# A change to a kernel

A Trainium2 kernel in Tile for eight cores. Each change is traced through the code before it is run; then its result is given, and at the end why.

## The inputs

From the reference program:

~~~python
D_MODEL = 1024
BATCH = 1
SEQ = 256
DEPTH = 2
N_A_LAYERS = DEPTH // 2
N_B_LAYERS = DEPTH - N_A_LAYERS
CONV_WIDTH = 3
FFN_HIDDEN = -(-8 * D_MODEL // (3 * 256)) * 256
N_HEADS = 16
N_KV_GROUPS = 4
HEADS_PER_GROUP = N_HEADS // N_KV_GROUPS
HEAD_DIM = 64
L_CMP = 32
D_CMP = 16
L_SLC = 64
N_SEL = 16
WINDOW = 512
CMP_HIDDEN = 256
Q_BLOCK = 64
N_KV_SETS = 6
RMS_EPS = 1e-5
NEG_INF = -1e30
FORCE_BONUS = 1e4
kernel_name = "yoco_shortconv_nsa_hybrid"
_drawn_inputs = setup_float32
def setup_float32(seed: int = 0) -> dict:
    key = jax.random.key(0)
    ks = jax.random.split(key, 24)
    def w(k, shape, fan_in):
        return jax.random.normal(k, shape, jnp.float32) * (fan_in ** -0.5)
    def gain(k, shape):
        return 1.0 + 0.02 * jax.random.normal(k, shape, jnp.float32)
    D, F = D_MODEL, FFN_HIDDEN
    kv_w = N_KV_GROUPS * HEAD_DIM
    qg_w = N_HEADS * HEAD_DIM + 3 * N_HEADS
    return {
        "x": jax.random.normal(ks[0], (BATCH, SEQ, D), jnp.float32),
        "a_norm": gain(ks[1], (N_A_LAYERS, D)),
        "a_w_in": w(ks[2], (N_A_LAYERS, D, 3 * D), D),
        "a_conv": w(ks[3], (N_A_LAYERS, CONV_WIDTH, D), CONV_WIDTH),
        "a_w_out": w(ks[4], (N_A_LAYERS, D, D), D),
        "kv_norm": gain(ks[5], (D,)),
        "w_kv": w(ks[6], (D, N_KV_SETS * kv_w), D),
        "cmp_pe_k": 0.02 * jax.random.normal(ks[7], (L_CMP, HEAD_DIM), jnp.float32),
        "cmp_w1_k": w(ks[8], (L_CMP * HEAD_DIM, CMP_HIDDEN), L_CMP * HEAD_DIM),
        "cmp_w2_k": w(ks[9], (CMP_HIDDEN, HEAD_DIM), CMP_HIDDEN),
        "cmp_pe_v": 0.02 * jax.random.normal(ks[10], (L_CMP, HEAD_DIM), jnp.float32),
        "cmp_w1_v": w(ks[11], (L_CMP * HEAD_DIM, CMP_HIDDEN), L_CMP * HEAD_DIM),
        "cmp_w2_v": w(ks[12], (CMP_HIDDEN, HEAD_DIM), CMP_HIDDEN),
        "b_norm": gain(ks[13], (N_B_LAYERS, D)),
        "b_w_qg": w(ks[14], (N_B_LAYERS, D, qg_w), D),
        "b_w_o": w(ks[15], (N_B_LAYERS, N_HEADS * HEAD_DIM, D), N_HEADS * HEAD_DIM),
        "f_norm": gain(ks[16], (DEPTH, D)),
        "f_w_gu": w(ks[17], (DEPTH, D, 2 * F), D),
        "f_w_down": w(ks[18], (DEPTH, F, D), F),
        "final_norm": gain(ks[19], (D,)),
    }
def setup_float32(seed=0):
    import zlib
    import numpy as np
    out = dict(_drawn_inputs(seed))
    spreads = {}
    factors = {'kv_norm': 8.0,
     'cmp_pe_k': 26.177,
     'cmp_pe_v': 64.0,
     'b_norm': 8.0,
     'f_norm': 3.616,
     'final_norm': 8.043}
    for name, (base, spread) in spreads.items():
        noise = np.random.default_rng([zlib.crc32(name.encode()), seed]).standard_normal(out[name].shape)
        drawn = base * np.exp(spread * noise) if base else spread * noise
        out[name] = __import__('jax').numpy.asarray(drawn.astype(out[name].dtype))
    for name, factor in factors.items():
        out[name] = (out[name] * factor).astype(out[name].dtype)
    return out
def setup_inputs():
    return {k: jnp.asarray(v).astype(jnp.bfloat16) for k, v in setup_float32(0).items()}
~~~

## The kernel

This version passes the check below. Parts that the changes do not touch are left out, as marked.

~~~python
import numpy as np
import ml_dtypes
from concourse import mybir
import concourse.bass as bass
F32 = mybir.dt.float32
F16 = mybir.dt.float16
BF = mybir.dt.bfloat16
I32 = mybir.dt.int32
AF = mybir.ActivationFunctionType
ALU = mybir.AluOpType
AX = mybir.AxisListType
ALL8 = ("core_a", "core_b", "hbm")
T = 128
FH = 352
# ... lines 15 to 26 left out
def _consts(nc):
# ... lines 28 to 36 left out
    cbf = np.concatenate([mask, mask.T, cm, cmt], 1).astype(ml_dtypes.bfloat16)
    q = (np.arange(64)[:, None] % 16 == np.arange(64)[None, :] % 16).astype(np.float32)
    rv = (np.arange(128) >= 31).astype(np.float32)[:, None]
    c32 = np.concatenate([np.concatenate([q, np.zeros((64, 64))], 0), rv], 1).astype(np.float32)
# ... lines 41 to 54 left out
def kernel(tc, ins, outs):
    nc = tc.nc
    V, S, G, PE, SY = nc.vector, nc.scalar, nc.gpsimd, nc.tensor, nc.sync
    out = outs[0]
    pid = nc.sync.partition_id()
    deye, d16, did, dbf, d32, dqa, dka = _consts(nc)
    H = range(2)
    with tc.sbuf_pool(name="w", bufs=1) as wp, tc.sbuf_pool(name="wk", bufs=2) as wk, \
            tc.psum_pool(name="mm", bufs=6) as pm, tc.psum_pool(name="tp", bufs=2) as pt, \
            tc.manual_schedule():
        def mm(name="mm"):
            return pm.tile([128, 512], F32, name=name, tag="mm")
        def tp(name="tp"):
            return pt.tile([128, 1024], F16, name=name, tag="tp")
        def sb(name, shape, dt=F16):
            return wp.tile(shape, dt, name=name)
        def tmp(name, shape, dt=F32):
            return wk.tile(shape, dt, name=name, tag=name)
        def bt(ap, shape):
            return ap.unsqueeze(len(ap.shape)).to_broadcast(shape)
        flight = []
        def dep(i, on):
            tc.add_manual_dep(i.ins, on.ins.name, mybir.DependencyInfo(
                mybir.DependencyClass.Sync, mybir.DependencyReason.DATA), reason="load window")
        def load(out_, in_, gated=True, after=None):
            i = SY.dma_start(out=out_, in_=in_)
            if after is not None:
                dep(i, after)
            if gated:
                if len(flight) >= 4:
                    tc.add_manual_dep(i.ins, flight[-4].ins.name, mybir.DependencyInfo(
                        mybir.DependencyClass.Sync, mybir.DependencyReason.DATA), reason="bounded queue")
                flight.append(i)
            return i
        xt = [sb(f"xt{h}", [128, 1024], BF) for h in H]
        eyeb = sb("eyeb", [128, 128], BF)
        ga8 = sb("ga8", [8, 128], BF)
        gst = sb("gst", [7, 128], BF)
        identbf = eyeb[:]
        SY.dma_start(out=xt[0][:], in_=ins["x"][0, 0:T, :])
        S.dma_start(out=eyeb[:], in_=deye[:, :])
        S.dma_start(out=ga8[:], in_=ins["a_norm"][0].rearrange("(j p) -> j p", p=128))
        S.dma_start(out=xt[1][:], in_=ins["x"][0, T:2 * T, :])
        dumb = sb("dumb", [128, 512], BF)
# ... lines 99 to 101 left out
        onesb = sb("onesb", [128, 1], BF)
        V.memset(onesb[:], 1.0)
        kvr = sb("kvr", [128, 2, 16, 18])
        G.memset(kvr[:], 0.0)
        vt = [sb(f"vt{h}", [128, 2, 65]) for h in H]
        vc = sb("vc", [15, 65])
        for t in vt:
            G.memset(t[:, :, 64:65], 1.0)
        G.memset(vc[:, 64:65], 1.0)
        def warm(n, cols=512):
            for _ in range(n):
                d = mm("warm")
                PE.matmul(d[:, 0:cols], dumb[:, 0:128], dumb[:, 0:cols], start=True, stop=True)
        wview = ins["a_w_in"][0].rearrange("(k p) (t c) -> p k t c", p=128, t=3)
        win = [sb(f"win{t}", [128, 8, 128], BF) for t in range(3)]
        def load_win(t):
            for k in (0, 4):
                load(win[t][:, k:k + 4, :], wview[:, k:k + 4, t, bass.ds(pid * 128, 128)])
        load_win(1)
        load(gst[0:3, :], ins["a_conv"][0], False)
# ... lines 122 to 127 stand in the diff
        id16 = sb("id16", [128, 128])
        ident16 = id16[:]
        xown = sb("xown", [128, 2, 128], BF)
        load(xown[:], ins["x"][0].rearrange("(h p) c -> p h c", p=128)[:, :, bass.ds(pid * 128, 128)])
        wout = sb("wout", [128, 8, 128], BF)
# ... lines 133 to 153 stand in the diff
        kT = sb("kT", [66, 2, 256])
# ... lines 155 to 173 stand in the diff
        def load_rest(after):
            load_w1(1, after)
            for i, n in enumerate("kv"):
                load(w2[i][:], ins[f"cmp_w2_{n}"].rearrange("(k p) c -> p k c", p=128), False)
            load(wo[:], ins["b_w_o"][0].rearrange("(p j) c -> p j c", j=8))
            load_gu(1)
            load_dn(1)
            load(pmat[:, bass.ds(pid * 128, 128)], did[:, :], False)
            load(c16[:], d16[:, :])
# ... lines 183 to 202 stand in the diff
            return dg
        bu_all = [sb(f"bu_all{h}", [128, 8, T]) for h in H]
        o_all = [sb(f"o_all{h}", [128, 8, T]) for h in H]
        hg_all = [[sb(f"hg_all{i}{h}", [128, 8, T]) for h in H] for i in range(3)]
        ss_all = [[sb(f"ss_all{i}{h}", [128, 8, 1], F32) for h in H] for i in range(3)]
        p_all = [sb(f"p_all{h}", [128, 8, T]) for h in H]
        f_all = [sb(f"f_all{h}", [128, 1024]) for h in H]
        y_all = [sb(f"y_all{h}", [64, 8, 256], BF) for h in H]
        wka = sb("wka", [128, 8, 256])
        wkb = sb("wkb", [128, 8, 262])
        shared = [t[:] for t in (*bu_all, *o_all, *hg_all[0], *hg_all[1], *hg_all[2], *ss_all[0], *ss_all[1], *ss_all[2], *p_all, *f_all, *y_all, wka, wkb)]
        with tc.collective(replica_groups=[list(range(8))], shared_outs=shared, sems=len(shared)) as cc:
            sems = iter(cc.sems)
            def send(dst, src, **kw):
                s = next(sems)
                inc = cc.remote_dma_broadcast_einops(dst, src, remote_sem=s, **kw)
                cc.wait_inc(s, inc, acquire=[dst])
            AG = "R p f -> S p R f"
# ... lines 221 to 227 stand in the diff
            gA = sb("gA", [128, 8], F32)
            V.tensor_copy(out=gA[:], in_=gap[:, 0:8])
            xps = []
            for h in H:
                ps = tp("xps").bitcast(BF)
                for k in range(8):
                    PE.transpose(ps[:, k * 128:(k + 1) * 128], xt[h][:, k * 128:(k + 1) * 128], identbf)
                xps.append(ps)
# ... lines 236 to 253 stand in the diff
            cv = sb("cv", [128, 2 + 256])
            V.memset(cv[:, 0:2], 0.0)
# ... lines 256 to 268 stand in the diff
                PE.matmul(pr[:, h * T:(h + 1) * T], ones32[:], dg0[h][:], start=True, stop=True)
            r2b = sb("r2b", [128, 256], F32)
# ... lines 271 to 279 stand in the diff
                PE.matmul(pu_[:, 0:256], cvd[:, j, :], cv[:, j:j + 256], start=j == 0, stop=j == 2)
            bb = sb("bb", [128, 256], F32)
            V.tensor_mul(out=bb[:], in0=pcv[0][:, 0:256], in1=rb0[:])
            for h in H:
                bu = sb(f"bu{h}", [128, T])
                V.tensor_mul(out=bu[:], in0=pu_[:, h * T:(h + 1) * T], in1=bb[:, h * T:(h + 1) * T])
                send(bu_all[h][:], bu[:], **AGX)
            warm(3)
            hgs = [[sb(f"hg{i}{h}", [128, T]) for h in H] for i in range(3)]
# ... lines 289 to 321 stand in the diff
                V.tensor_copy(out=kvr[:, i, 0:16:2, 16], in_=ps[:, 0:8])
                V.tensor_copy(out=kvr[:, i, 0:16:2, 17], in_=ps[:, 8:16])
            KS = ((0, 128), (1, 128), (2, 96))
            def ffn(l, i, down, first=None, mid=None, last=None):
                pg, pu, act, actT = [], [], [None] * 2, [None] * 2
# ... lines 327 to 350 stand in the diff
                    for k, n in KS:
# ... lines 352 to 400 stand in the diff
                for r in range(8):
# ... lines 402 to 410 stand in the diff
                x = hg_all[1][h]
                first = None
                if 0 in js:
                    pj[h], pv[h] = mm("pj"), mm("pv")
                for j in js:
                    o, w = ((256, wka[:, :, 0:128]), (128, wka[:, :, 128:256]), (0, wkb[:, :, 0:128]), (None, None))[j]
                    for k in range(8):
                        if j < 3:
                            m_ = PE.matmul(pj[h][:, o:o + T], w[:, k, :], x[:, k, :], start=k == 0, stop=k == 7)
                        else:
                            m_ = PE.matmul(pv[h][:, 0:134], x[:, k, :], wkb[:, k, 128:262], start=k == 0, stop=k == 7)
                        first = first or m_
                return first
            r, rt, rb1 = [None] * 2, [None] * 2, [None] * 2
            dg1 = [None] * 2
            def rstd_row(h):
                pr = mm("pr")
                PE.matmul(pr[:, 0:T], ones32[:], dg1[h][:], start=True, stop=True)
# ... lines 429 to 435 stand in the diff
            def evac_kvr(h):
                n0 = 8 * h
                raw = pj[h][:, 256:384].rearrange("p (n m) -> p m n", m=16)
                rm = rb1[h][:].rearrange("p (n m) -> p m n", m=16)
                for i in range(2):
                    p = slice(64 * i, 64 * i + 64)
                    V.tensor_mul(out=kvr[0:64, i, :, n0:n0 + 8], in0=raw[p], in1=rm[p])
                S.copy(out=kvr[64:128, :, 0:15, n0:n0 + 8], in_=kvr[0:64, :, 1:16, n0:n0 + 8])
                S.copy(out=kvr[64:128, :, 15, 7 * h:7 * h + 7 + h], in_=kvr[0:64, :, 0, n0 + 1 - h:n0 + 8])
            def evac_qk(h):
                t0 = h * T
                for b in range(2):
                    V.tensor_mul(out=kT[0:64, b, t0:t0 + T], in0=pj[h][64 * b:64 * b + 64, 128:256], in1=rb1[h][64 * b:64 * b + 64, :])
                for hd in range(2):
                    V.scalar_tensor_tensor(out=qT[h][0:64, hd, :], in0=pj[h][64 * hd:64 * hd + 64, 0:128], scalar=0.125,
                                           in1=rb1[h][64 * hd:64 * hd + 64, :], op0=ALU.mult, op1=ALU.mult)
            def evac_v(h):
                gate[h] = sb(f"gate{h}", [128, 6], F32)
                S.activation(out=gate[h][:], in_=pv[h][:, 128:134], func=AF.Tanh, scale=r[h][:, 0:1])
                S.activation(out=vt[h][:, :, 0:64], in_=pv[h][:, 0:128].rearrange("p (a b) -> p a b", a=2), func=AF.Copy, scale=rt[h][:, 0:1])
            def fix_gate(h):
                V.tensor_scalar(out=gate[h][:], in0=gate[h][:], scalar1=0.5, scalar2=0.5, op0=ALU.mult, op1=ALU.add)
                if h == 0:
                    V.tensor_scalar_mul(out=gate[h][:, 0:6:3], in0=gate[h][:, 0:6:3], scalar1=c32[:, 64:65])
            def bc(ap, n):
                return ap.unsqueeze(1).to_broadcast([ap.shape[0], n, ap.shape[1]])
            nm, st, ET, po, so, pso = [None] * 2, [None] * 2, [None] * 2, [None] * 2, [None] * 2, [None] * 2
            sc = [None] * 2
            def scores(h):
                if h == 0:
                    s = mm("s")
                    for hd in range(2):
                        PE.matmul(s[:, 256 * hd:256 * hd + 256], qT[0][:, hd, :], kT[:, :, 0:T], start=hd == 0, stop=False)
                    PE.matmul(s[:].rearrange("p (u k) -> p u k", u=4), identbf, bc(mask, 4), start=False, stop=True)
                    sc[h] = [s]
                else:
                    sc[h] = []
                    for hd in range(2):
                        s = mm("s")
                        PE.matmul(s[:], qT[1][:, hd, :], kT[:, :, :], start=True, stop=False)
                        PE.matmul(s[:].rearrange("p (b k) -> p b k", b=2)[:, :, T:2 * T], identbf, bc(mask, 2), start=False, stop=True)
                        sc[h].append(s)
            def maxima(h, hd=0):
                if hd == 0:
                    nm[h] = sb(f"nm{h}", [128, 4], BF)
                n = 4 >> h
                V.tensor_reduce(out=nm[h][:, 2 * hd:2 * hd + n], in_=sc[h][hd][:].rearrange("p (u k) -> p u k", u=n), axis=AX.X, op=ALU.max, negate=True)
            def scoresT(h):
                st[h] = []
                for kt in range(h + 1):
                    s = mm("st")
                    for b in range(2):
                        PE.matmul(s[:, 256 * b:256 * b + 256], kT[:, b, kt * T:(kt + 1) * T], qT[h][:], start=b == 0, stop=False)
                    if kt == h:
                        PE.matmul(s[:].rearrange("p (u k) -> p u k", u=4), identbf, bc(maskT, 4), start=False, stop=False)
                    st[h].append(s)
            def softmax(h):
                ET[h] = sb(f"ET{h}", [128, h + 1, 512])
                for kt in range(h + 1):
                    for b in range(2):
                        for hd in range(2):
                            o = 256 * b + 128 * hd
                            PE.matmul(st[h][kt][:, o:o + T], nm[h][:, 2 * hd + b:2 * hd + b + 1].to_broadcast([128, T]), identbf, start=False, stop=b == 1 and hd == 1)
                    S.activation(out=ET[h][:, kt, :], in_=st[h][kt][:], func=AF.Exp)
            def pv_main(h):
                po[h] = mm("po")
                for hd in range(2):
                    for b in range(2):
                        o = 65 * (3 * hd + 1 + b)
                        for kt in range(h + 1):
                            PE.matmul(po[h][:, o:o + 65], ET[h][:, kt, 256 * b + 128 * hd:256 * b + 128 * hd + T], vt[kt][:, b, :],
                                      start=kt == 0, stop=kt == h)
            def weigh(h, lo, hi):
                w = tmp(f"w{lo}", [128, 2, 3])
                pov = po[h][:, 0:390].rearrange("p (a b c) -> p a b c", a=2, b=3)
                gv = gate[h][:].rearrange("p (a b) -> p a b", a=2)
                V.reciprocal(out=w[:, :, lo:hi], in_=pov[:, :, lo:hi, 64])
                if lo == 0:
                    for hd in range(2):
                        V.tensor_scalar(out=so[h][:, 0, hd, :], in0=pov[:, hd, 0, 0:64], scalar1=w[:, hd, 0:1], scalar2=gv[:, hd, 0:1], op0=ALU.mult, op1=ALU.mult)
                else:
                    V.tensor_mul(out=w[:, :, lo:hi], in0=w[:, :, lo:hi], in1=gv[:, :, lo:hi])
                    V.tensor_mul(out=so[h][:, lo:hi, :, :].rearrange("p b a d -> p a b d"), in0=pov[:, :, lo:hi, 0:64], in1=bt(w[:, :, lo:hi], [128, 2, hi - lo, 64]))
# ... lines 519 to 584 stand in the diff
                          bc(cbf[0:15, 286 + T * h:286 + T * h + T], 2), start=False, stop=False)
            for h in H:
                for hd in range(2):
                    u = 2 * h + hd
                    PE.matmul(sct[0:15, u * T:(u + 1) * T], nmc[:, u:u + 1].to_broadcast([128, 15]), identbf, start=False, stop=u == 3)
# ... lines 590 to 618 stand in the diff
                S.activation(out=sqt[:], in_=ones32[:, 0:1], func=AF.Sqrt)
            epst = sb("epst", [64, 1], F32)
# ... lines 621 to 626 stand in the diff
                sqf = tmp("sqf", [64, 256])
                ssf = tmp("ssf", [64, 1])
                S.activation(out=sqf[:], in_=pf[0:64, 0:256], func=AF.Square, accum_out=ssf[:, 0:1])
                yg = tmp("yg", [64, 256])
                V.tensor_mul(out=yg[:], in0=pf[0:64, 0:256], in1=gfin[:])
                pq = mm("pq")
                PE.matmul(pq[0:64, 0:1], c32[0:64, 0:64], ssf[:], start=True, stop=True)
                rf = tmp("rf", [64, 1])
                S.activation(out=rf[:], in_=pq[0:64, 0:1], func=AF.Sqrt, scale=1.0 / 1024, bias=epst[:, 0:1])
                V.reciprocal(out=rf[:], in_=rf[:])
                yo = sb(f"yo{h}", [64, 256], BF)
                V.tensor_scalar_mul(out=yo[:], in0=yg[:], scalar1=rf[:, 0:1])
                send(y_all[h][:], yo[:], repeat=AG)
            for h in H:
                for j in range(4):
                    eng = SY if j % 2 == 0 else S
                    eng.dma_start(out=out[0, h * T:(h + 1) * T, 256 * j:256 * j + 256].rearrange("(r q) c -> q r c", r=8),
                                  in_=y_all[h][16 * j:16 * j + 16, :, :])
~~~

## The check

Each version is built for the chip and then run in the instruction-level simulator with its race detector on. The run must end, and the outputs must be finite and agree with the reference within bounds. A version can fail by a data race, a semaphore race, a deadlock, NaN or inf, wrong values, a read of memory that it has not written, or a refusal by the build. The simulator fills memory that was never written with NaN and refuses most reads of bytes that still belong to an earlier tile. Tile gives a tile its slot at its first write; tiles of one tag take their slots in the order in which the code first writes them, while other ready work may be reordered; a deadlock over slots is found when the kernel is built.

## Change 1, to the kernel above

~~~diff
--- before.py
+++ after.py
@@ -122,6 +122,9 @@
         load(gst[3:5, :], ins["f_norm"][:, :], False)
         load(gst[5:6, :], ins["kv_norm"][:].unsqueeze(0), False)
         load(gst[6:7, :], ins["b_norm"][:, :], False)
+        pe = [sb(f"pe{i}", [16, 128], BF) for i in range(2)]
+        for i, n in enumerate("kv"):
+            load(pe[i][:], ins[f"cmp_pe_{n}"].rearrange("(a b) d -> a (b d)", b=2), False)
         load_win(2)
         load_win(0)
         c16 = sb("c16", [128, 112])
@@ -133,21 +136,18 @@
         load(wout[:], ins["a_w_out"][0].rearrange("(p j) c -> p j c", j=8))
         wgu = [sb(f"wgu{l}", [128, 8, 2, FH], BF) for l in range(2)]
         wdn = [sb(f"wdn{l}", [128, 3, 1024], BF) for l in range(2)]
-        def load_gu(l):
+        def load_gu(l, which=(0, 1, 2, 3), after=None):
             gv = ins["f_w_gu"][l].rearrange("(k p) (t c) -> p k t c", p=128, t=2)
-            for k0 in (0, 4):
-                for t in range(2):
-                    load(wgu[l][:, k0:k0 + 4, t, :], gv[:, k0:k0 + 4, t, bass.ds(pid * FH, FH)])
+            for w in which:
+                t, k0 = w // 2, 4 * (w % 2)
+                load(wgu[l][:, k0:k0 + 4, t, :], gv[:, k0:k0 + 4, t, bass.ds(pid * FH, FH)], after=after)
         def load_dn(l):
             for k in range(2):
                 load(wdn[l][:, k, :], ins["f_w_down"][l, 128 * k:128 * k + 128, :])
             load(wdn[l][0:96, 2, :], ins["f_w_down"][l, 256:352, :])
-        load_gu(0)
+        load_gu(0, (0,))
         wkvr = sb("wkvr", [128, 6, 4, 64], BF)
-        load(wkvr[:], ins["w_kv"].rearrange("p (t g d) -> p t g d", t=6, g=4))
         wqgr = sb("wqgr", [128, 1072], BF)
-        load(wqgr[:], ins["b_w_qg"][0])
-        load_dn(0)
         cbf = sb("cbf", [128, 542], BF)
         c32 = sb("c32", [128, 65], F32)
         qT = [sb(f"qT{h}", [66, 2, 128]) for h in H]
@@ -155,19 +155,21 @@
         kcT = sb("kcT", [66, 15])
         w1 = [sb(f"w1{i}", [128, 16, 256], BF) for i in range(2)]
         w2 = [sb(f"w2{i}", [128, 2, 64], BF) for i in range(2)]
-        pe = [sb(f"pe{i}", [16, 128], BF) for i in range(2)]
         wo = sb("wo", [128, 8, 128], BF)
         pmat = sb("pmat", [128, 1024])
         gfin = sb("gfin", [64, 256], BF)
         G.memset(pmat[:], 0.0)
-        for h in H:
-            load(qT[h][64:66, :, :].rearrange("p a b -> p (a b)"), dqa[:, bass.ds(pid, 1), :].rearrange("a o b -> a (o b)"), False)
-        load(kT[64:66, :, :].rearrange("p a b -> p (a b)"), dka[:, 0:512], False)
-        load(kcT[64:66, :], dka[:, 512:527], False)
-        for i, n in enumerate("kv"):
-            load(pe[i][:], ins[f"cmp_pe_{n}"].rearrange("(a b) d -> a (b d)", b=2), False)
-        load(cbf[:], dbf[:, :])
-        load(c32[:], d32[:, :], False)
+        def load_mid(after):
+            load_gu(0, (2, 3), after)
+            load(wkvr[:], ins["w_kv"].rearrange("p (t g d) -> p t g d", t=6, g=4))
+            load(wqgr[:], ins["b_w_qg"][0])
+            load_dn(0)
+            for h in H:
+                load(qT[h][64:66, :, :].rearrange("p a b -> p (a b)"), dqa[:, bass.ds(pid, 1), :].rearrange("a o b -> a (o b)"), False)
+            load(kT[64:66, :, :].rearrange("p a b -> p (a b)"), dka[:, 0:512], False)
+            load(kcT[64:66, :], dka[:, 512:527], False)
+            load(cbf[:], dbf[:, :])
+            load(c32[:], d32[:, :], False)
         def load_w1(i, after):
             for q in range(4):
                 load(w1[i][:, 4 * q:4 * q + 4, :], ins[f"cmp_w1_{'kv'[i]}"][512 * q:512 * q + 512, :].rearrange("(k p) c -> p k c", p=128), after=after)
@@ -183,20 +185,22 @@
             for j in range(4):
                 load(gfin[16 * j:16 * j + 16, :], ins["final_norm"][256 * j:256 * j + 256].unsqueeze(0).to_broadcast([16, 256]), False)
         mask, maskT = cbf[:, 0:128], cbf[:, 128:256]
-        def rsqrt16(vs, name):
-            rs = [sb(f"{name}r{i}", [128, 1], F32) for i in range(len(vs))]
-            a = [tmp(f"ra{i}", [128, 1]) for i in range(len(vs))]
-            y = [tmp(f"ry{i}", [128, 1]) for i in range(len(vs))]
-            for i, v in enumerate(vs):
-                V.tensor_scalar(out=a[i][:].bitcast(I32), in0=v.bitcast(I32), scalar1=1, scalar2=None, op0=ALU.arith_shift_right)
-            for i, v in enumerate(vs):
-                V.tensor_scalar(out=y[i][:].bitcast(I32), in0=a[i][:].bitcast(I32), scalar1=-1.0, scalar2=float(0x5f3759df), op0=ALU.mult, op1=ALU.add)
-            for c, o in ((-3.0, y), (-12.0, rs)):
-                for i, v in enumerate(vs):
-                    V.scalar_tensor_tensor(out=a[i][:], in0=y[i][:], scalar=v, in1=y[i][:], op0=ALU.mult, op1=ALU.mult)
-                for i, v in enumerate(vs):
-                    V.scalar_tensor_tensor(out=o[i][:], in0=a[i][:], scalar=c, in1=y[i][:], op0=ALU.add, op1=ALU.mult)
-            return rs
+        def rsqrt16(v, name):
+            o = sb(f"{name}r", [128, 1], F32)
+            a = sb(f"{name}a", [128, 1], F32)
+            y = sb(f"{name}y", [128, 1], F32)
+            steps = [lambda: V.tensor_scalar(out=a[:].bitcast(I32), in0=v.bitcast(I32), scalar1=1, scalar2=None, op0=ALU.arith_shift_right),
+                     lambda: V.tensor_scalar(out=y[:].bitcast(I32), in0=a[:].bitcast(I32), scalar1=-1.0, scalar2=float(0x5f3759df),
+                                             op0=ALU.mult, op1=ALU.add)]
+            for c, d in ((-3.0, y), (-12.0, o)):
+                steps.append(lambda: V.scalar_tensor_tensor(out=a[:], in0=y[:], scalar=v, in1=y[:], op0=ALU.mult, op1=ALU.mult))
+                steps.append(lambda c=c, d=d: V.scalar_tensor_tensor(out=d[:], in0=a[:], scalar=c, in1=y[:], op0=ALU.add, op1=ALU.mult))
+            return o, steps
+        def run(*lists):
+            for i in range(max(len(l) for l in lists)):
+                for l in lists:
+                    if i < len(l):
+                        l[i]()
         def spread(r, name):
             dg = tmp("dg", [128, 128])
             V.tensor_scalar(out=dg[:], in0=ident16, scalar1=r[:, 0:1], scalar2=2.0, op0=ALU.mult, op1=ALU.mult)
@@ -221,7 +225,7 @@
             AGX = dict(repeat="R (q j) t -> S (R q) j t", sizes={"j": 8})
             A2A = "R p S t -> S p R t"
             warm(6)
-            xT = sb("xT", [128, 8, 256])
+            xT = sb("xT", [128, 2, 8, T])
             ss0 = sb("ss0", [128, 2], F32)
             gap = mm("gap").bitcast(BF)
             PE.transpose(gap[:, 0:8], ga8[:], eyeb[0:8, 0:8])
@@ -236,18 +240,22 @@
             for h in H:
                 scr = tmp("scr", [128, 1024], BF)
                 S.activation(out=scr[:], in_=xt[h][:], func=AF.Square, accum_out=ss0[:, h:h + 1])
-            for h, a, n in ((0, 0, 4), (1, 0, 4), (0, 4, 4)):
-                V.tensor_mul(out=xT[:, a:a + n, h * T:(h + 1) * T], in0=xps[h][:, a * 128:(a + n) * 128].rearrange("p (k t) -> p k t", k=n),
+            gps = mm("gps").bitcast(BF)
+            PE.transpose(gps[:, 0:7], gst[0:7, :], eyeb[0:7, 0:7])
+            for h, a, n in ((0, 0, 4), (0, 4, 4), (1, 0, 4)):
+                V.tensor_mul(out=xT[:, h, a:a + n, :], in0=xps[h][:, a * 128:(a + n) * 128].rearrange("p (k t) -> p k t", k=n),
                              in1=bt(gA[:, a:a + n], [128, n, T]))
             for k in range(4, 8):
-                S.activation(out=xT[:, k, T:2 * T], in_=xps[1][:, k * 128:(k + 1) * 128], func=AF.Copy, scale=gA[:, k:k + 1])
+                S.activation(out=xT[:, 1, k, :], in_=xps[1][:, k * 128:(k + 1) * 128], func=AF.Copy, scale=gA[:, k:k + 1])
             warm(3)
             S.copy(out=ident16, in_=identbf)
             v0 = sb("v0", [128, 2], F32)
             V.tensor_scalar_add(out=v0[:], in0=ss0[:], scalar1=1024 * 1e-5)
-            r0 = rsqrt16([v0[:, 0:1], v0[:, 1:2]], "r0")
-            dg0 = [spread(r0[h], "") for h in H]
+            r0 = [rsqrt16(v0[:, h:h + 1], f"r0{h}") for h in H]
+            run(r0[0][1], r0[1][1])
+            dg0 = [spread(r0[h][0], "") for h in H]
             gT = sb("gT", [128, 7], F32)
+            V.tensor_copy(out=gT[:], in_=gps[:, 0:7])
             FG = [gT[:, 3:4], gT[:, 4:5]]
             GK, GB = gT[:, 5:6], gT[:, 6:7]
             cvd = sb("cvd", [128, 3, 128], BF)
@@ -256,13 +264,8 @@
             pcv = [mm(f"pcv{t}") for t in range(3)]
             def inproj(t):
                 for k in range(8):
-                    PE.matmul(pcv[t][:, 0:256], win[t][:, k, :], xT[:, k, :], start=k == 0, stop=k == 7)
+                    PE.matmul(pcv[t][:, 0:256], win[t][:, k, :], xT[:, :, k, :], start=k == 0, stop=k == 7)
             inproj(1)
-            gps = mm("gps").bitcast(BF)
-            PE.transpose(gps[:, 0:7], gst[0:7, :], eyeb[0:7, 0:7])
-            V.tensor_copy(out=gT[:], in_=gps[:, 0:7])
-            for j in range(3):
-                S.activation(out=cvd[:, j, :], in_=identbf, func=AF.Copy, scale=gT[:, j:j + 1])
             inproj(2)
             pr = mm("pr")
             for h in H:
@@ -271,9 +274,12 @@
             S.activation(out=r2b[:], in_=pr[:, 0:256], func=AF.Square)
             rb0 = sb("rb0", [128, 256], F32)
             S.copy(out=rb0[:], in_=pr[:, 0:256])
+            for j in range(3):
+                S.activation(out=cvd[:, j, :], in_=identbf, func=AF.Copy, scale=gT[:, j:j + 1])
             csb = sb("csb", [128, 256], F32)
             V.tensor_mul(out=csb[:], in0=pcv[1][:, 0:256], in1=r2b[:])
-            V.tensor_mul(out=cv[:, 2:258], in0=pcv[2][:, 0:256], in1=csb[:])
+            cv_ = V.tensor_mul(out=cv[:, 2:258], in0=pcv[2][:, 0:256], in1=csb[:])
+            load_gu(0, (1,), cv_)
             inproj(0)
             pu_ = mm("pconv")
             for j in range(3):
@@ -289,33 +295,39 @@
             hr = [[sb(f"hr{i}{h}", [128, T]) for h in H] for i in range(3)]
             hr[1] = hgs[1]
             ssb = [[sb(f"ssb{i}{h}", [128, 1], F32) for h in H] for i in range(3)]
-            def part_ss(i, h, src):
+            def square(src):
                 sq = tmp("sq", [128, T], BF)
                 S.activation(out=sq[:], in_=src, func=AF.Square)
+                return sq
+            def part_ss(i, h, sq):
                 pss = mm("pss")
                 PE.matmul(pss[:, 0:1], sq[:], onesb[:], start=True, stop=True)
-                V.tensor_scalar_add(out=ssb[i][h][:], in0=pss[:, 0:1], scalar1=128 * 1e-5)
+                return lambda: V.tensor_scalar_add(out=ssb[i][h][:], in0=pss[:, 0:1], scalar1=128 * 1e-5)
             def send_ss(i, h):
                 send(ss_all[i][h][:], ssb[i][h][:], repeat=AG)
             def rstd16(i, h):
-                ss = tmp("ssr", [128, 1])
-                V.reduce_sum(out=ss[:], in_=ss_all[i][h][:].rearrange("p r o -> p o r"), axis=AX.X)
-                return rsqrt16([ss[:, 0:1]], f"rs{i}{h}")[0]
-            def out_proj(i, wt, all_, res, gain, nw):
+                ss = sb(f"ss{i}{h}", [128, 1], F32)
+                r_, steps = rsqrt16(ss[:, 0:1], f"rs{i}{h}")
+                return r_, [lambda: V.reduce_sum(out=ss[:], in_=ss_all[i][h][:].rearrange("p r o -> p o r"), axis=AX.X)] + steps
+            def out_proj(i, wt, all_, res, gain, nw, then=None):
+                sq = []
                 for h in H:
                     ps = mm("pwo")
                     PE.matmul(ps[:, 0:T], *res(h), start=True, stop=False)
                     for j in range(8):
                         PE.matmul(ps[:, 0:T], wt[:, j, :], all_[h][:, j, :], start=False, stop=j == 7)
-                    S.activation(out=hgs[i][h][:], in_=ps[:, 0:T], func=AF.Copy, scale=gain)
+                    e_ = S.activation(out=hgs[i][h][:], in_=ps[:, 0:T], func=AF.Copy, scale=gain)
+                    if h == 0 and then:
+                        then(e_)
                     send(hg_all[i][h][:], hgs[i][h][:], repeat=AG)
+                    sq.append(square(ps[:, 0:T]))
                     V.tensor_copy(out=hr[i][h][:], in_=ps[:, 0:T])
                 warm(nw)
                 for h in H:
-                    part_ss(i, h, hr[i][h][:])
+                    part_ss(i, h, sq[h])()
                 for h in H:
                     send_ss(i, h)
-            out_proj(0, wout, bu_all, lambda h: (xown[:, h, :], identbf), FG[0], 4)
+            out_proj(0, wout, bu_all, lambda h: (xown[:, h, :], identbf), FG[0], 3, load_mid)
             for i in range(2):
                 ps = tp("peps").bitcast(BF)
                 PE.transpose(ps[:, 0:16], pe[i][:], eyeb[0:16, 0:16])
@@ -327,24 +339,21 @@
                 for h in H:
                     pg.append(mm("pg"))
                     pu.append(mm("pu"))
-                def gu(h, ks):
+                def gu(h, t, ks):
                     for k in ks:
-                        m_ = PE.matmul(pg[h][:, 0:FH], hg_all[i][h][:, k, :], wgu[l][:, k, 0, :], start=k == 0, stop=k == 7)
-                        PE.matmul(pu[h][:, 0:FH], hg_all[i][h][:, k, :], wgu[l][:, k, 1, :], start=k == 0, stop=k == 7)
-                        if k == 0 and h == 0 and first:
+                        m_ = PE.matmul((pg, pu)[t][h][:, 0:FH], hg_all[i][h][:, k, :], wgu[l][:, k, t, :], start=k == 0, stop=k == 7)
+                        if k == 0 and h == 0 and t == 0 and first:
                             first(m_)
-                r, rr = [], []
-                for h in H:
-                    r.append(rstd16(i, h))
-                    rr.append(tmp(f"rr{h}", [128, 1]))
-                    V.scalar_tensor_tensor(out=rr[h][:], in0=r[h][:], scalar=2.0, in1=r[h][:], op0=ALU.mult, op1=ALU.mult)
-                def swiglu(h):
-                    th = tmp("th", [128, FH])
-                    S.activation(out=th[:], in_=pg[h][:, 0:FH], func=AF.Tanh, scale=r[h][:, 0:1])
-                    a = tmp("a", [128, FH])
-                    V.scalar_tensor_tensor(out=a[:], in0=th[:], scalar=1.0, in1=pg[h][:, 0:FH], op0=ALU.add, op1=ALU.mult)
+                th, a = [None] * 2, [None] * 2
+                def tanh(h):
+                    th[h] = tmp("th", [128, FH])
+                    S.activation(out=th[h][:], in_=pg[h][:, 0:FH], func=AF.Tanh, scale=r[h][:, 0:1])
+                def mul1(h):
+                    a[h] = tmp("a", [128, FH])
+                    V.scalar_tensor_tensor(out=a[h][:], in0=th[h][:], scalar=1.0, in1=pg[h][:, 0:FH], op0=ALU.add, op1=ALU.mult)
+                def mul2(h):
                     act[h] = tmp("act", [128, FH], F16)
-                    V.scalar_tensor_tensor(out=act[h][:], in0=pu[h][:, 0:FH], scalar=rr[h][:, 0:1], in1=a[:], op0=ALU.mult, op1=ALU.mult)
+                    V.scalar_tensor_tensor(out=act[h][:], in0=pu[h][:, 0:FH], scalar=rr[h][:, 0:1], in1=a[h][:], op0=ALU.mult, op1=ALU.mult)
                 def turn(h):
                     ps = tp("aps")
                     actT[h] = tmp("actT", [128, 3, T], F16)
@@ -352,49 +361,64 @@
                         PE.transpose(ps[0:n, k * 128:(k + 1) * 128], act[h][:, 128 * k:128 * k + n], ident16)
                     V.tensor_copy(out=actT[h][:, 0:2, :].rearrange("p a b -> p (a b)"), in_=ps[:, 0:256])
                     S.copy(out=actT[h][0:96, 2, :], in_=ps[0:96, 256:384])
-                gu(0, range(8))
+                gu(0, 0, range(8))
+                rA, rB = rstd16(i, 0), rstd16(i, 1)
+                run(rA[1], rB[1])
+                r = [rA[0], rB[0]]
+                rr = [tmp(f"rr{h}", [128, 1]) for h in H]
+                for h in H:
+                    V.scalar_tensor_tensor(out=rr[h][:], in0=r[h][:], scalar=2.0, in1=r[h][:], op0=ALU.mult, op1=ALU.mult)
+                tanh(0)
+                gu(0, 1, range(8))
+                mul1(0)
+                mul2(0)
+                gu(1, 0, range(8))
+                tanh(1)
+                mul1(1)
                 if mid:
                     mid()
-                swiglu(0)
-                gu(1, range(7))
+                gu(1, 1, range(4))
                 turn(0)
-                gu(1, range(7, 8))
-                swiglu(1)
-                down(0, actT[0])
+                gu(1, 1, range(4, 8))
+                mul2(1)
+                down(0, actT, lambda: turn(1))
                 if last:
                     last()
-                turn(1)
-                down(1, actT[1])
+                down(1, actT)
             def evac2(dst, ps, hf):
                 if hf == 0:
                     S.copy(out=dst, in_=ps)
                 else:
-                    V.tensor_copy(out=dst, in_=ps)
-            def down0(h, actT):
+                    V.tensor_copy(out=dst[:, 0:256], in_=ps[:, 0:256])
+                    S.copy(out=dst[:, 256:512], in_=ps[:, 256:512])
+            def down0(h, actT, between=None):
                 part = tmp("part", [128, 8, T], F16)
                 for hf in range(2):
                     pd = mm("pd")
                     for m in range(4):
                         for k, n in KS:
                             PE.matmul(pd[:, m * T:(m + 1) * T], wdn[0][0:n, k, (4 * hf + m) * 128:(4 * hf + m + 1) * 128],
-                                      actT[0:n, k, :], start=k == 0, stop=k == 2)
+                                      actT[h][0:n, k, :], start=k == 0, stop=k == 2)
                     evac2(part[:, 4 * hf:4 * hf + 4, :].rearrange("p a b -> p (a b)"), pd[:], hf)
+                    if hf == 0 and between:
+                        between()
                 send(p_all[h][:], part[:], rearrange=A2A)
             def send_w():
                 wsa = sb("wsa", [128, 8, 256])
                 wsb = sb("wsb", [128, 8, 262])
-                for e in range(2):
+                for e, E in ((0, V), (1, G)):
                     va = wsa[:, e::2, :].rearrange("p g (t d) -> p t g d", t=4)
-                    V.tensor_scalar_mul(out=va[:, 0:3], in0=wkvr[:, 0:3], scalar1=GK)
-                    V.tensor_scalar_mul(out=va[:, 3], in0=wkvr[:, 4], scalar1=GK)
+                    E.tensor_scalar_mul(out=va[:, 0:3], in0=wkvr[:, 0:3], scalar1=GK)
+                    E.tensor_scalar_mul(out=va[:, 3], in0=wkvr[:, 4], scalar1=GK)
                     vb = wsb[:, e::2, 128:256].rearrange("p g (t d) -> p t g d", t=2)
-                    V.tensor_scalar_mul(out=vb, in0=wkvr[:, 3:6:2], scalar1=GK)
+                    E.tensor_scalar_mul(out=vb, in0=wkvr[:, 3:6:2], scalar1=GK)
                 S.activation(out=wsb[:, :, 0:128], in_=wqgr[:, 0:1024].rearrange("p (s c) -> p s c", s=8), func=AF.Copy, scale=GB)
                 S.activation(out=wsb[:, :, 256:262], in_=wqgr[:, 1024:1072].rearrange("p (s c) -> p s c", s=8), func=AF.Copy, scale=GB)
                 send(wka[:], wsa[:], rearrange=A2A)
                 send(wkb[:], wsb[:], rearrange=A2A)
             ffn(0, 0, down0, lambda m: load_w1(0, m), send_w)
-            warm(3)
+            add_ss = [None] * 2
+            bias = sb("bias", [128, 4], F32)
             for h in H:
                 ps = mm("psum")
                 PE.matmul(ps[:, 0:T], ident16, hr[0][h][:], start=True, stop=False)
@@ -402,9 +426,19 @@
                     PE.matmul(ps[:, 0:T], ident16, p_all[h][:, r, :], start=False, stop=r == 7)
                 V.tensor_copy(out=hgs[1][h][:], in_=ps[:, 0:T])
                 send(hg_all[1][h][:], hgs[1][h][:], repeat=AG)
-                part_ss(1, h, hgs[1][h][:])
+                sq = square(hgs[1][h][:])
+                if h == 0:
+                    pb = mm("pb")
+                    for c in range(2):
+                        for l in range(16):
+                            m, a0 = (2 * l, 16) if l < 8 else (2 * l - 16, 17)
+                            PE.matmul(pb[:, c:c + 1], w1[0][:, l, c * 128:(c + 1) * 128], kvr[:, 0, m, a0:a0 + 1], start=l == 0, stop=l == 15)
+                add_ss[h] = part_ss(1, h, sq)
+                if h == 0:
+                    add_ss[0]()
                 send_ss(1, h)
-            warm(2)
+            V.tensor_copy(out=bias[:, 0:2], in_=pb[:, 0:2])
+            warm(1)
             pj, pv = [None] * 2, [None] * 2
             gate = [None] * 2
             def proj(h, js):
@@ -429,7 +463,6 @@
                 rb1[h] = sb(f"rb1{h}", [128, T], F32)
                 S.copy(out=rb1[h][:], in_=pr[:, 0:T])
             def rstd_col(h):
-                r[h] = rstd16(1, h)
                 dg1[h] = spread(r[h], "")
                 rt[h] = tmp(f"rt{h}", [128, 1])
                 V.tensor_scalar_mul(out=rt[h][:], in0=r[h][:], scalar1=2.0)
@@ -519,66 +552,66 @@
             def collect(h, bs):
                 for b in bs:
                     PE.matmul(pso[h][:, 0:T], so[h][:, b, :, :].rearrange("p a d -> p (a d)"), ident16, start=b == 1, stop=b == 0)
+            def hidden(i, n):
+                ph = mm("ph")
+                for c in range(2):
+                    for l in range(16):
+                        m, a0 = (2 * l, 0) if l < 8 else (2 * l - 16, 1)
+                        PE.matmul(ph[:, 32 * c:32 * c + n], w1[i][:, l, c * 128:(c + 1) * 128], kvr[:, i, m, a0:a0 + n], start=l == 0, stop=l == 15)
+                return ph[:, 0:64].rearrange("p (a b) -> p a b", a=2)
+            hb = [sb(f"hb{i}", [128, 2, 15], F32) for i in range(2)]
+            th = [sb(f"tht{i}", [128, 2, 15], F32) for i in range(2)]
+            hidT = [sb(f"hidT{i}", [128, 2, 15]) for i in range(2)]
+            def add_bias(i, phv):
+                V.tensor_add(out=hb[i][:], in0=phv[:, :, 0:15], in1=bt(bias[:, 2 * i:2 * i + 2], [128, 2, 15]))
+                S.activation(out=th[i][:], in_=hb[i][:], func=AF.Tanh, scale=0.5)
+            def silu2(i):
+                V.scalar_tensor_tensor(out=hidT[i][:], in0=th[i][:], scalar=1.0, in1=hb[i][:], op0=ALU.add, op1=ALU.mult)
             m_ = proj(0, range(4))
             load_rest(m_)
+            rA, rB = rstd16(1, 0), rstd16(1, 1)
+            r = [rA[0], rB[0]]
+            run(rA[1][:4])
+            add_ss[1]()
+            run(rA[1][4:])
             rstd_col(0)
+            run(rB[1])
             rstd_col(1)
+            rstd_row(0)
             proj(1, range(2))
-            rstd_row(0)
+            rstd_row(1)
             proj(1, range(2, 4))
-            rstd_row(1)
-            evac_v(0)
             evac_qk(0)
             evac_kvr(0)
+            evac_kvr(1)
             scores(0)
             scoresT(0)
-            evac_v(1)
-            evac_kvr(1)
             maxima(0)
             evac_qk(1)
+            evac_v(0)
+            evac_v(1)
+            phk = hidden(0, 15)
+            add_bias(0, phk)
+            phv = hidden(1, 17)
             softmax(0)
-            ph = mm("ph")
-            for i in range(2):
-                for c in range(2):
-                    o_ = (2 * i + c) * 32
-                    for l in range(16):
-                        m, a0 = (2 * l, 0) if l < 8 else (2 * l - 16, 1)
-                        PE.matmul(ph[:, o_:o_ + 17], w1[i][:, l, c * 128:(c + 1) * 128], kvr[:, i, m, a0:a0 + 17], start=l == 0, stop=l == 15)
-            phv = ph[:, 0:128].rearrange("p (a b) -> p a b", a=4)
-            hidT = sb("hidT", [128, 4, 15])
-            bias = sb("bias", [128, 4], F32)
-            hb = tmp("hb", [128, 4, 15])
-            th = tmp("tht", [128, 4, 15])
-            scores(1)
-            scoresT(1)
-            pv_main(0)
-            maxima(1, 0)
-            V.tensor_copy(out=bias[:], in_=phv[:, :, 16])
-            V.tensor_add(out=hb[:], in0=phv[:, :, 0:15], in1=bt(bias[:], [128, 4, 15]))
-            S.activation(out=th[:], in_=hb[:], func=AF.Tanh, scale=0.5)
-            maxima(1, 1)
-            V.scalar_tensor_tensor(out=hidT[:], in0=th[:], scalar=1.0, in1=hb[:], op0=ALU.add, op1=ALU.mult)
+            silu2(0)
             pk = tp("pk").bitcast(F32)
             for c in range(2):
-                PE.matmul(pk[0:64, 0:15], w2[0][:, c, :], hidT[:, c, :], start=c == 0, stop=c == 1)
-            for c in range(2):
-                PE.matmul(pk[0:15, 64:128], hidT[:, 2 + c, :], w2[1][:, c, :], start=c == 0, stop=c == 1)
+                PE.matmul(pk[0:64, 0:15], w2[0][:, c, :], hidT[0][:, c, :], start=c == 0, stop=c == 1)
+            V.tensor_copy(out=bias[:, 2:4], in_=phv[:, :, 16])
+            add_bias(1, phv)
             V.tensor_scalar_mul(out=kcT[0:64, :], in0=pk[0:64, 0:15], scalar1=0.5)
-            softmax(1)
-            S.activation(out=vc[:, 0:64], in_=pk[0:15, 64:128], func=AF.Copy, scale=0.5)
+            scores(1)
             nmc = sb("nmc", [128, 4], BF)
             psc, sct = mm("psc"), mm("sct")
             for h in H:
                 for hd in range(2):
                     PE.matmul(psc[:, 15 * (2 * h + hd):15 * (2 * h + hd) + 15], qT[h][:, hd, :], kcT[:], start=h == 0 and hd == 0, stop=False)
                 PE.matmul(psc[:, 30 * h:30 * h + 30].rearrange("p (a b) -> p a b", a=2), identbf, bc(cbf[:, 256 + 15 * h:271 + 15 * h], 2), start=False, stop=h == 1)
-            for h in H:
-                fix_gate(h)
+            silu2(1)
             V.tensor_reduce(out=nmc[:], in_=psc[:, 0:60].rearrange("p (u k) -> p u k", u=4), axis=AX.X, op=ALU.max, negate=True)
-            for h in H:
-                so[h] = sb(f"so{h}", [128, 3, 2, 64])
-                pso[h] = tp("pso").bitcast(F32)
-            weigh(0, 1, 3)
+            maxima(1, 0)
+            maxima(1, 1)
             for h in H:
                 PE.matmul(sct[0:15, 256 * h:256 * h + 256], kcT[:], qT[h][:], start=h == 0, stop=False)
                 PE.matmul(sct[0:15, 256 * h:256 * h + 256].rearrange("p (a b) -> p a b", a=2), eyeb[0:15, 0:15],
@@ -590,29 +623,47 @@
             ETc = sb("ETc", [15, 512])
             for h in H:
                 S.activation(out=ETc[:, 256 * h:256 * h + 256], in_=sct[0:15, 256 * h:256 * h + 256], func=AF.Exp)
-            pv_main(1)
-            collect(0, (1, 2))
-            weigh(1, 1, 3)
-            for h in H:
+            pvc = tp("pvc").bitcast(F32)
+            for c in range(2):
+                PE.matmul(pvc[0:15, 0:64], hidT[1][:, c, :], w2[1][:, c, :], start=c == 0, stop=c == 1)
+            S.activation(out=vc[:, 0:64], in_=pvc[0:15, 0:64], func=AF.Copy, scale=0.5)
+            pv_main(0)
+            for h in H:
+                so[h] = sb(f"so{h}", [128, 3, 2, 64])
+            def pv_cmp(h):
                 for hd in range(2):
                     PE.matmul(po[h][:, 65 * 3 * hd:65 * 3 * hd + 65], ETc[:, (2 * h + hd) * T:(2 * h + hd + 1) * T], vc[:], start=True, stop=True)
-            collect(1, (1, 2))
-            for h in H:
-                weigh(h, 0, 1)
-                collect(h, (0,))
+            def finish(h):
+                collect(h, (1, 2, 0))
                 ob = sb(f"ob{h}", [128, T])
                 S.copy(out=ob[:], in_=pso[h][:, 0:T])
                 send(o_all[h][:], ob[:], **AGX)
-            warm(4)
-            out_proj(2, wo, o_all, lambda h: (ident16, hgs[1][h][:]), FG[1], 4)
-            def down1(h, actT):
+            fix_gate(0)
+            fix_gate(1)
+            weigh(0, 1, 3)
+            scoresT(1)
+            softmax(1)
+            pv_cmp(0)
+            weigh(0, 0, 1)
+            pv_main(1)
+            pv_cmp(1)
+            weigh(1, 1, 3)
+            weigh(1, 0, 1)
+            for h in H:
+                pso[h] = tp("pso").bitcast(F32)
+                finish(h)
+            warm(2)
+            out_proj(2, wo, o_all, lambda h: (ident16, hgs[1][h][:]), FG[1], 3)
+            def down1(h, actT, between=None):
                 part = sb(f"partf{h}", [128, 1024])
                 for hf in range(2):
                     pd = mm("pdf")
                     PE.matmul(pd[:], hr[2][h][:], pmat[:, hf * 512:(hf + 1) * 512], start=True, stop=False)
                     for k, n in KS:
-                        PE.matmul(pd[:], actT[0:n, k, :], wdn[1][0:n, k, hf * 512:(hf + 1) * 512], start=False, stop=k == 2)
+                        PE.matmul(pd[:], actT[h][0:n, k, :], wdn[1][0:n, k, hf * 512:(hf + 1) * 512], start=False, stop=k == 2)
                     evac2(part[:, 512 * hf:512 * hf + 512], pd[:], hf)
+                    if hf == 0 and between:
+                        between()
                 send(f_all[h][:], part[:], rearrange="R (S q) c -> S (R q) c", sizes={"q": 16})
             def pre_sqrt():
                 sqt = tmp("sqt", [128, 1])
@@ -621,6 +672,8 @@
             V.memset(epst[:], 1e-5)
             ffn(1, 2, down1, last=pre_sqrt)
             for h in H:
+                if h == 1:
+                    warm(4)
                 pf = mm("pf")
                 for j in range(4):
                     PE.matmul(pf[0:64, 0:256], c16[:, 48 - 16 * j:112 - 16 * j], f_all[h][:, 256 * j:256 * j + 256], start=j == 0, stop=j == 3)
~~~

### Trace

1. Hunks in order.
 - h1: `pe` tiles are created and loaded before `load_win(2)`.
 - h2: `load_gu` takes `which` and `after`. Only piece 0 is loaded at once.
 - h3: wkvr, wqgr, wdn[0], qT/kT/kcT rows 64:66, cbf and c32 move into `load_mid`.
 - h4: `rsqrt16` returns a tile and a list of closures, and `run` interleaves such lists. The tmp tags ra/ry become sb tiles.
 - h5-h8: xT becomes [128,2,8,128]. gps and gT move ahead, cvd moves later, and `load_gu(0,(1,),cv_)` is added.
 - h9: `square` is split off, and `part_ss` returns a lambda instead of writing ssb. `out_proj` gains `then`.
 - h10-h11: ffn is reordered, `turn(1)` runs inside `down(0)`, evac2 is split over V and S, and send_w splits between V and G.
 - h12: the layer-1 sum loop gains pb, `add_ss` and `bias`.
 - h13-h15: r[h] comes from the main body. The compression path is split into hidden/add_bias/silu2, and the attention order changes.
 - h16: down1 takes the actT list, and `warm(4)` is added before the second final reduction.

2. Loads. With `t, k0 = w // 2, 4 * (w % 2)`, w=0 is gate k 0:4, w=1 gate k 4:8, w=2 up k 0:4 and w=3 up k 4:8. Pieces 0, 1 and (2,3) together cover wgu[0], all before `ffn(0, ...)`. `load_rest` calls `load_gu(1)` with all four. Does the SP queue wait on something behind it? `cv_` needs win[1] and win[2], whose loads stand before it. `e_` needs wout, xown and bu_all. The bu_all chain needs win[0], also issued earlier. `load_w1(0, m)` waits on the first gate matmul, which needs wgu[0] piece 0 and hg_all[0][0]. No wait points forward.

3. Moved loads against their readers. wkvr and wqgr are first read in send_w, wdn[0] in down0, cbf in scores, and c32 in fix_gate and the tail. All follow `out_proj(0, ..., 3, load_mid)`. pe is read in the peps transposes, after its load. `identbf` and gst feed gps in its new place; gst rows 0:7 are all loaded by then.

4. Closures in `rsqrt16`. The first lambda of each round uses only a, y and v, which do not change. The second binds c and d as defaults. Round one gives y = (a-3)y, round two o = (a-12)y, as before. rstd16's list has 7 steps with reduce_sum first; `[:4]` and `[4:]` cover it once. Names such as r00r and rs10a are distinct, and `ss10` differs from `ss0`.

5. xT. `xT[:, :, k, :]` is [128,2,128], 256 columns in h,t order, matching pcv 0:256. Writers: h0 k 0:4, h0 k 4:8, h1 k 0:4 on V, h1 k 4:8 on S. Complete.

6. out_proj. `sq` has two slots, and sq[0] and sq[1] are both live until the pss matmuls: exactly two. Here `part_ss(i, h, sq[h])()` carries the trailing call, so ssb[0][h] and ssb[2][h] are written before `send_ss(i, h)`.

7. ffn slots (mm, 6 banks). pg0, pu0, pg1, pu1 are first written in that order. pg0 and pu0 end at mul2(0). During down(0), pd joins only what remains, as pu1 ended at mul2(1). `turn(1)` follows mul2(1), so act[1] exists. th, a, act and actT have two slots for two uses. evac2 with hf=1 reads pd from V and S in one bank; Tile orders same-bank pairs.

8. send_w on G. `G.tensor_scalar_mul` reads wkvr and gT and writes wsa/wsb, all SBUF, so the Trainium skill's bar on GpSimd touching PSUM is not met. Slots e=0 and e=1 are disjoint group rows.

9. The layer-1 loop, by hand. The lines are `add_ss[h] = part_ss(1, h, sq)`, then `if h == 0: add_ss[0]()`, then `send_ss(1, h)`.
 - Trip h=0: the pss matmul runs, the closure is stored and called, V writes ssb[1][0], and the send reads ssb[1][0]. Good.
 - Trip h=1: the pss matmul runs and the closure is stored but not called. `send_ss(1, 1)` then issues `send(ss_all[1][1][:], ssb[1][1][:], repeat=AG)`.

 Who has written ssb[1][1] by then? Its creation is `ssb = [[sb(f"ssb{i}{h}", [128, 1], F32) ...` with no memset. Its only writer is the V.tensor_scalar_add inside `part_ss`. The other `part_ss` calls use i=0 and i=2. The one call for (1,1) is `add_ss[1]()`, well below, after `run(rA[1][:4])`.

10. Could dependency tracking rescue that order? Dependencies come from access history in trace order. The send is traced with no writer before it, so it gets no read-after-write edge. The later write can only be placed behind the send as a write-after-read. The send therefore reads 4 bytes per partition in a tile that has had no first write, hence no slot and no contents. rB's reduce_sum over ss_all[1][1] would take all eight cores' such values. This is certain on every schedule.

11. pb. Columns 0 and 1 are separate groups run one after the other. The second start clears bits only after column 0 is finished, so data stands. kvr columns 16 and 17 at even m hold pe. `bias[:, 0:2]` is copied before add_bias(0).

12. hidden(1,17) reads a0:a0+17, up to column 17 of 18, and phv column 16 gives bias 2:4. hidden(0,15) fills 0:15 and only 0:15 is read.

13. Slots later. pss of h=1 stays live until `add_ss[1]()`; with pj0 and pv0 that is three. At scoresT(0): pj1, pv0, pv1, s and st are five. At psc/sct: two score tiles plus two. At pv_main(1): po0 and po1, with st freed by softmax. No count passes six. tp: pk, pvc, then two pso, at most two live.

14. po banks: pv_cmp starts clear bits under completed groups, whose data stays readable. `collect` in order 1, 2, 0 starts at b=1 and stops at b=0, with so[h] fully written by both weigh calls.

15. Weighing. Steps 2-8 and 11-14 close. Step 9 stands alone: the second half's sum of squares is sent before its deferred add writes it. The forecast is a read of never-written memory at that send. If the build or simulator let it through, NaN in ss_all[1][1] would follow, but the read comes first. A build-time refusal is the smaller alternative.

Verdict before the run: it reads memory that it has not written, or goes out of bounds (chance of passing: 3 in 100).

### Result

The version read memory that it had not written, or went out of bounds.

~~~text
concourse.bass_interp.WorkerFailure: Worker process crashed during simulation: 1 (exit code 1), 3 (exit code 1), 4 (exit code 1), 5 (exit code 1), 6 (exit code 1), 7 (exit code 1), 8 (exit code 1)
Worker 1 raised RuntimeError: Attempt to read data for sbuf tensor ssb11_365 (id: 106) accessed memory that's uninitialized
(The other workers' errors are in this exception's `raised`, and on stderr.)
~~~

## Trying a fix

Step 9 of the trace found this: `ssb11` in worker 1's line is `ssb[1][1]`, sent by `send_ss(1, 1)` in the loop before `add_ss[1]()` writes it. The send has to follow that deferred add; moving it there keeps the deferral.

~~~diff
--- before.py
+++ after.py
@@ -437,5 +437,5 @@
                 if h == 0:
                     add_ss[0]()
-                send_ss(1, h)
+                    send_ss(1, 0)
             V.tensor_copy(out=bias[:, 0:2], in_=pb[:, 0:2])
             warm(1)
@@ -574,4 +574,5 @@
             run(rA[1][:4])
             add_ss[1]()
+            send_ss(1, 1)
             run(rA[1][4:])
             rstd_col(0)
~~~

The add now precedes the send of `ssb[1][1]`, and `run(rB[1])`, which reads `ss_all[1][1]`, still follows. No other send lies between the old and new places, so each send keeps its semaphore. Tile counts do not change. V waits first only for the first half's sums, which every core has already sent, so no cycle forms. The remaining risk is a second fault in the reordered attention. Chance of passing: 85 in 100.

The patched version passed the check.

The pass confirms that the sum of squares of half 1 is now written before it is sent, in the simulator; the patched version was not run on a chip. The patch cures the fault. The deferral stays; given up is only the early issue of that send, which now follows the first four steps of `rA` on V. Most hunks ran only together, so the pass proves none of them alone.

## Why change 1 failed

The deciding rule comes from the code and the way Tile records accesses: in straight code a read gets a read-after-write dependency only on writers traced before it. Before the change, `part_ss` issued the `V.tensor_scalar_add` itself, so in both trips of the loop the write was traced before `send_ss(1, h)`, and Tile ordered the two.

A chip would be harmed (not run): the broadcast would carry whatever bytes SBUF held, and `rB`'s `reduce_sum` over `ss_all[1][1]` would build the second half's rstd from them on every core.

The trace in hindsight. The forecast was right, by the true cause. Step 9 decided it by running both trips of the loop, and step 10 showed that no dependency rescues the order.

Step 13 is false in "At pv_main(1): po0 and po1": the last reader of `po[0]`, `weigh(0, 0, 1)`, is traced before `pv_main(1)`, so of the two only `po[1]` is live there. The count was too high, which does not harm the bound of six. Step 1 puts the change to `down1` in h16, but it stands in h15; h16 only adds `warm(4)`.

Step 10's "no slot" was a guess about the build: the build accepted the tile and the simulator met the read. The failing run ended early; the patched version's pass settles the bank and queue doubts of steps 2, 7 and 11 for the simulator.

To carry over. When a helper that wrote a buffer is changed to return a closure, find for each index and each loop trip the call that runs it, and check that it is traced before the first send or read of that buffer.
